# A change to a kernel

A Trainium2 kernel in raw Bass. Each change is traced through the code before it is run; then its result is given, and at the end why.

## The inputs

From the reference program:

~~~python
D_MODEL = 1024
BATCH = 1
SEQ = 1024
DEPTH = 1
CHUNK = 64
Q_BLOCK = 128
EPS = 1e-6
CONV_CH = D_MODEL
CONV_WIDTH = 31
MLA_HEADS = 8
QK_NOPE = 128
QK_ROPE = 64
V_DIM = 128
Q_LORA = D_MODEL // 4
KV_LORA = D_MODEL // 4
ROPE_THETA = 10000.0
PEER_HEADS = 8
PEER_KEYS = 128
PEER_EXPERTS = PEER_KEYS * PEER_KEYS
PEER_QDIM = 256
PEER_TOPK = 16
TOKEN_BLOCK = 128
IN_SIZES = (CONV_CH, CONV_CH, Q_LORA, KV_LORA, QK_ROPE, D_MODEL, D_MODEL)
IN_COLS = sum(IN_SIZES)
IN_SPLITS = [int(i) for i in np.cumsum(IN_SIZES)[:-1]]
kernel_name = "hybrid_conformer_mla_peer_block"
_drawn_inputs = setup_inputs
def setup_inputs(seed: int = 0) -> dict:
    key = jax.random.key(seed)
    ks = jax.random.split(key, 24)
    def nrm(k, shape, scale):
        return jax.random.normal(k, shape, dtype=jnp.float32) * scale
    def gain(k, shape):
        return 1.0 + nrm(k, shape, 0.02)
    L = DEPTH
    return {
        "x": nrm(ks[0], (BATCH, SEQ, D_MODEL), 1.0),
        "norm_mix_g": gain(ks[1], (L, D_MODEL)),
        "w_in": nrm(ks[2], (L, D_MODEL, IN_COLS), D_MODEL ** -0.5),
        "b_gate": nrm(ks[3], (L, 2, D_MODEL), 0.02),
        "conv_dw": nrm(ks[4], (L, CONV_WIDTH, CONV_CH), CONV_WIDTH ** -0.5),
        "conv_dw_b": nrm(ks[5], (L, CONV_CH), 0.02),
        "conv_ln_g": gain(ks[6], (L, CONV_CH)),
        "conv_ln_b": nrm(ks[7], (L, CONV_CH), 0.02),
        "conv_w_pw": nrm(ks[8], (L, CONV_CH, D_MODEL), CONV_CH ** -0.5),
        "q_norm_g": gain(ks[9], (L, Q_LORA)),
        "w_q_up": nrm(ks[10], (L, Q_LORA, MLA_HEADS * (QK_NOPE + QK_ROPE)), Q_LORA ** -0.5),
        "kv_norm_g": gain(ks[11], (L, KV_LORA)),
        "w_kv_up": nrm(ks[12], (L, KV_LORA, MLA_HEADS * (QK_NOPE + V_DIM)), KV_LORA ** -0.5),
        "mla_w_o": nrm(ks[13], (L, MLA_HEADS * V_DIM, D_MODEL), (MLA_HEADS * V_DIM) ** -0.5),
        "w_out": nrm(ks[14], (L, D_MODEL, D_MODEL), D_MODEL ** -0.5),
        "norm_ffn_g": gain(ks[15], (L, D_MODEL)),
        "peer_w_q": nrm(ks[16], (L, D_MODEL, PEER_HEADS * PEER_QDIM), D_MODEL ** -0.5),
        "peer_sub_keys": nrm(ks[17], (L, PEER_HEADS, 2, PEER_KEYS, PEER_QDIM // 2), (PEER_QDIM // 2) ** -0.5),
        "peer_u": nrm(ks[18], (L, PEER_EXPERTS, D_MODEL), D_MODEL ** -0.5),
        "peer_v": nrm(ks[19], (L, PEER_EXPERTS, D_MODEL), D_MODEL ** -0.5),
        "norm_final_g": gain(ks[20], (D_MODEL,)),
    }
def setup_inputs(seed=0):
    import zlib
    import numpy as np
    out = dict(_drawn_inputs(seed))
    spreads = {}
    factors = {'norm_mix_g': 6.937,
     'b_gate': 8.0,
     'conv_dw_b': 4.627,
     'conv_ln_g': 7.296,
     'conv_ln_b': 8.0,
     'q_norm_g': 8.0,
     'kv_norm_g': 8.0,
     'norm_ffn_g': 8.0,
     'peer_w_q': 3.954,
     'peer_sub_keys': 3.959,
     'peer_u': 4.358,
     'peer_v': 3.944,
     'norm_final_g': 2.951}
    for name, (base, spread) in spreads.items():
        noise = np.random.default_rng([zlib.crc32(name.encode()), seed]).standard_normal(out[name].shape)
        drawn = base * np.exp(spread * noise) if base else spread * noise
        out[name] = __import__('jax').numpy.asarray(drawn.astype(out[name].dtype))
    for name, factor in factors.items():
        out[name] = (out[name] * factor).astype(out[name].dtype)
    return out
~~~

## The kernel

This version passes the check below. Parts that the changes do not touch are left out, as marked.

~~~python
import math
import numpy as np
P = 128
D = 1024
T = 1024
KC = D // P
HALF = 512
TAPS = 31
HEADS = 8
NOPE, ROPE, VDIM = 128, 64, 128
LORA = 256
LC = LORA // P
QT = T // P
CHUNK = 64
# ... lines 15 to 18 left out
SCALE = 1.0 / math.sqrt(NOPE + ROPE)
THETA = 10000.0
W_LATENT = 0
W_GLU = 5
W_GATE = W_GLU + 16
W_MLAOUT = W_GATE + 16
# ... lines 25 to 39 stand in the diff
J_OUT = J_CONVOUT + 8
J_NORM_H = J_OUT + 8
J_ROUTER = J_NORM_H + 1
R_JOBS = 8
R_QUERY, R_SCORE, R_HIDDEN = 0, 3, (2, 5, 6, 7)
J_SEL = J_ROUTER + 8 * R_JOBS
J_G = J_SEL + 3
G_TOK = 8
G_BATCH = 64
G_BLOCKS = T // G_BATCH
G_JOBS = 20
GROUP = 2
# ... lines 52 to 59 left out
V_GMIX, V_BM, V_BC, V_DWB, V_LNG, V_LNB, V_QG, V_KG, V_GFFN, V_GFIN = 0, 8, 16, 24, 32, 40, 48, 50, 52, 60
V_DW = 68
V_COLS = V_DW + KC * TAPS
def build(nc, xT, wproj, whead, keysT, uT, vtab, vecs, tables, rotary, outT):
    import concourse.bass as bass
    from concourse import mybir
    f32, f32r, u32 = mybir.dt.float32, mybir.dt.float32r, mybir.dt.uint32
    ALU, ACT, AX = mybir.AluOpType, mybir.ActivationFunctionType, mybir.AxisListType
    mm = nc.tensor.matmul
    base = (nc.sbuf_base + 31) // 32 * 32
    def at(name, shape, kib, dt=f32):
        return nc.alloc_sbuf_tensor_at(name, shape, dt, offset=base + int(kib * 1024))
    in_hi = at("in_hi", [P, KC, T], 0, f32r)
    in_lo = at("in_lo", [P, KC, T], 32, f32r)
    act = at("act", [P, KC, T], 0)
# ... lines 75 to 90 stand in the diff
    w2_lo = at("w2_lo", [P, 2, KC, P], 153, f32r)
    wring = at("wring", [P, 4, KC, P], 129)
    latent = at("latent", [P, 4, T], 145)
    k_rope = at("k_rope", [ROPE, T], 161)
    rot = at("rot", [P, T], 165)
    rstd = at("rstd", [P, T], 169)
# ... lines 97 to 103 stand in the diff
    expsum = at("expsum", [P, 2], 204.625)
    spare = at("spare", [P, 32], 204.75)
    ones, ident, iota = tabs[:, 0, :], tabs[:, 1, :], tabs[:, 2, :]
    x_hi = at("x_hi", [P, KC, T], 32, f32r)
    x_lo = at("x_lo", [P, KC, T], 64, f32r)
# ... lines 109 to 147 left out
    ahead_lo = at("ahead_lo", [P, 2, KC, P], 16, f32r)
    ahead_out = at("ahead_out", [P, 2, T], 24)
    g_dram = nc.dram_tensor("g_dram", [G_BLOCKS, P, P * G_BATCH], f32).ap()
    h_dram = nc.dram_tensor("h_dram", [P, KC, T], f32).ap()
    gate_dram = nc.dram_tensor("gate_dram", [16, P, T], f32).ap()
# ... lines 153 to 161 stand in the diff
        centred=1, ln_ready=1, silu_ready=1, y_hi_ready=1, y_split=1, merged_ready=1, m_hi_ready=1, m_split=1, h_ready=1,
        xn_ready=1, xhi_ready=1, xlo_ready=1, wq_hi_ready=1, wq_split=1,
        shifted_ready=1, weight_exp=1, sel_ready=1, selT_ready=1, hot_ready=1,
        a_ready=1, a_hi_ready=1, a_split=1, u_hi_ready=1, u_split=1, v_hi_ready=1, v_split=1,
        final_ready=1, dve_step=1)
    S = {}
    for name, n in names.items():
        made = [nc.alloc_semaphore(f"{name}{k}" if n > 1 else name) for k in range(n)]
        S[name] = made if n > 1 else made[0]
    job_done, slot_free = S["job_done"], S["slot_free"]
    def wait_job(eng, j):
        eng.wait_ge(job_done, j + 1)
    def wait_slot(eng, j, rounds=0):
        eng.wait_ge(slot_free[j % 4], rounds + j // 4)
    def wait_read(eng, j, rounds=0):
        eng.wait_ge(slot_free[j % 4], rounds + (j // 4 + 1))
    def flat(ap):
        return ap.rearrange("p a b -> p (a b)")
# ... lines 180 to 185 left out
    def _(sp):
        sp.dma_start(vec[:], vecs).then_inc(S["consts_in"], 16)
        sp.dma_start(tabs[:], tables).then_inc(S["consts_in"], 16)
        sp.dma_start(rot[:], rotary).then_inc(S["consts_in"], 16)
        for k in range(4):
            sp.dma_start(raw[:, 2 * k:2 * k + 2, :], xT[:, 2 * k:2 * k + 2, :]).then_inc(S["x_in"][k], 16)
            sp.dma_start(flat(wring[:, k]), wproj[k]).then_inc(S["w_in"][k], 16)
        def load_w(w, i=0):
            sp.dma_start(flat(wring[:, w % 4]), wproj[i * 4 + w]).then_inc(S["w_in"][w % 4], 16)
# ... lines 195 to 201 stand in the diff
        for w in range(24, W_GATE + 6):
            next_w(w)
        def gate_store(k, i=0, more=True):
            wait_read(sp, J_GATE + k, i)
            sp.dma_start(gate_dram[i * 4 + k], gate[:, k % 2]).then_inc(S["gate_out"][k % 2], 16)
            if more:
                next_w(W_GATE + k + 6, i)
        with sp.Fori(0, 3) as i:
            for k in range(4):
                gate_store(k, i)
        for k in range(12, 16):
            gate_store(k, more=k < 14)
        def load_gate(n, i=0):
            sp.dma_start(gate[:, n % 2], gate_dram[i * 4 + n]).then_inc(S["gate_in"][n % 2], 16)
        for k in range(2):
# ... lines 217 to 224 stand in the diff
                sp.wait_ge(S["gate_used"], i * 4 + m - 1)
                load_gate(m, i)
        for m in range(4):
            branch_loads(m)
        with sp.Fori(0, 3) as i:
# ... lines 230 to 234 left out
        for k in range(4):
            sp.dma_start(act[:, 2 * k:2 * k + 2, :], xT[:, 2 * k:2 * k + 2, :]).then_inc(S["x_again"][k], 16)
# ... lines 237 to 239 left out
        sp.dma_start(keys[:], keysT).then_inc(S["keys_in"], 16)
        sp.wait_ge(S["xn_ready"], 2 * KC)
        sp.dma_start(h_dram, act[:]).then_inc(S["h_out"], 16)
        sp.wait_ge(S["h_out"], 16)
        def load_ahead(n, i=0, step=0):
            sp.dma_start(flat(ahead_raw[:, n % 2]), uT[i * step + n]).then_inc(S["u_in"][n % 2], 16)
        def tile_ahead(n, j, i=0, step=0, jstep=0, more=True, between=None):
# ... lines 247 to 252 left out
            sp.dma_start(ahead_dram[i * step + n], ahead_out[:, n % 2]).then_inc(S["ahead_out"][n % 2], 16)
        load_ahead(0)
        load_ahead(1)
        def router_loads(i, h, more_w=True):
            if more_w:
                for k in range(2):
                    sp.wait_ge(S["wq_split"], i * 4 + (2 * h + k + 1))
                    load_w(W_ROUTER + 4 + 2 * h + k, i)
# ... lines 261 to 267 left out
        def g_loads(i, last=False):
            for q in range(4):
                def g_store():
                    wait_read(sp, J_G + 5 * q + 3, i * (G_JOBS // 4))
                    sp.dma_start(g_dram[i * 2 + q // 2],
                                 gblock[:, q // 2].rearrange("p a t -> p (a t)")).then_inc(S["g_out"][q // 2], 16)
# ... lines 274 to 278 left out
        for k in range(2):
            sp.wait_ge(S["g_out"][k], 16 * G_BLOCKS // 2)
            sp.wait_ge(S["ahead_out"][k], 16 * AHEAD // 2)
        def load_u(e, k):
            sp.dma_start(flat(u_raw[:, k]), uT[e]).then_inc(S["u_in"][k], 16)
        def load_v(e, k):
            sp.dma_start(v_raw[:, k], vtab[e]).then_inc(S["v_in"][k], 16)
        def load_g(g, k):
            cols = g_dram.rearrange("b p (g c) -> g p b c", c=GROUP * G_BATCH)
            sp.dma_start(g_raw[:, k], cols[g]).then_inc(S["g_in"][k], 16)
        def ahead_loads(s, k, first=False):
# ... lines 290 to 296 left out
            for n in range(GROUP):
                if not first:
                    sp.wait_ge(S["a_split"], s * 4 + 2 * k - 1 + n)
                sp.dma_start(hidden[:, n], ahead_dram[s * 4 + (2 * k + n)]).then_inc(S["hid_in"][n], 16)
        ahead_loads(0, 0, first=True)
        sp.dma_start(act[:], h_dram).then_inc(S["h_in"], 16)
# ... lines 303 to 329 left out
        for c in range(KC):
            sp.wait_ge(S["final_ready"], c + 1)
            sp.dma_start(outT[:, c, :], act[:, c, :]).then_inc(S["y_out"], 16)
        sp.wait_ge(S["y_out"], 16 * KC)
    @block.tensor
    def _(pe):
# ... lines 336 to 340 left out
        def project(j, w, in_hi, in_lo, i=0, by_chunk=None):
# ... lines 342 to 344 left out
            for half in range(2):
                cols = slice(half * HALF, (half + 1) * HALF)
# ... lines 347 to 351 left out
            last.then_inc(job_done, 1)
        def ones_sum(j, tiles):
            if j >= 4:
                wait_slot(pe, j)
            for n, (sem, value, tile, after) in enumerate(tiles):
                pe.wait_ge(sem, value)
                for half in range(2):
                    cols = slice(half * HALF, (half + 1) * HALF)
                    last = mm(ps[:, j % 4, cols], ones, tile[:, cols], start=n == 0, stop=n == len(tiles) - 1,
# ... lines 361 to 363 left out
            if tiles[-1][3] is None:
                last.then_inc(job_done, 1)
            else:
                pe.wait_ge(tiles[-1][3], used["sq"])
                pe.nop().then_inc(job_done, 1)
        def square_tiles(n):
            first = used["sq"]
            used["sq"] += n
            return [(S["sq_ready"], k + 1, squares[:, k % 2, :], S["sq_used"]) for k in range(first, first + n)]
        pe.wait_ge(S["consts_in"], 48)
        ones_sum(J_NORM_X, square_tiles(KC))
        for k in range(5):
# ... lines 376 to 380 left out
            for half in range(2):
                cols = slice(half * HALF, (half + 1) * HALF)
                for c in range(KC):
                    if k == 0 and half == 0:
                        pe.wait_ge(S["xlo_ready"], c + 1)
                    last = three_passes(ps[:, j % 4, cols], hi[:, c, :], lo[:, c, :], in_hi[:, c, cols],
                                        in_lo[:, c, cols], c == 0, c == KC - 1)
            last.then_inc(job_done, 1)
        ones_sum(J_NORM_Q, square_tiles(LC))
        ones_sum(J_NORM_KV, square_tiles(LC))
# ... lines 391 to 452 stand in the diff
        for c in range(4, KC):
            project(J_MLAOUT + c + 1, W_MLAOUT + c, in_hi, in_lo)
        with pe.Fori(0, 2) as i:
            for k in range(4):
                project(J_CONVOUT + k, W_CONVOUT + k, in_hi, in_lo, i, S["y_split"] if k == 0 else None)
        with pe.Fori(0, 2) as i:
# ... lines 459 to 461 left out
        def hidden_half(j, hi, lo, half):
            cols = slice(half * HALF, (half + 1) * HALF)
            for c in range(KC):
                last = three_passes(ps[:, j % 4, cols], hi[:, c, :], lo[:, c, :],
                                    x_hi[:, c, cols], x_lo[:, c, cols], c == 0, c == KC - 1)
            return last
        pe.wait_ge(S["xlo_ready"], 2 * KC)
        pe.wait_ge(S["keys_in"], 16)
        with pe.Fori(0, HEADS) as h:
            def queries(k):
# ... lines 472 to 474 left out
                for half in range(2):
                    last = hidden_half(j, wq_hi[:, k], wq_lo[:, k], half)
                last.then_inc(job_done, 1)
            def key_scores(k):
# ... lines 479 to 481 left out
                for t in range(QT):
                    last = mm(ps[:, j % 4, t * P:(t + 1) * P], query[:, k, t * P:(t + 1) * P],
                              keys[:, bass.ds(h * 2 + k, 1), :].rearrange("p a k -> p (a k)"), start=True, stop=True)
                last.then_inc(job_done, 1)
            def hidden_ahead(m):
# ... lines 487 to 491 left out
                last.then_inc(job_done, 1)
# ... lines 493 to 500 left out
        pe.wait_ge(S["sel_ready"], HEADS)
        for n in range(3):
# ... lines 503 to 506 left out
            last.then_inc(job_done, 1)
        with pe.Fori(0, G_BLOCKS // 2) as i:
            for q in range(4):
                def g_job(r):
# ... lines 511 to 516 left out
                    last.then_inc(job_done, 1)
# ... lines 518 to 525 left out
                hidden_half(j, ahead_hi[:, q % 2], ahead_lo[:, q % 2], 1).then_inc(job_done, 1)
        def hidden_job(j, s, e):
            wait_slot(pe, j, s * 5)
            hidden_half(j, u_hi[:, e], u_lo[:, e], 0)
            hidden_half(j, u_hi[:, e], u_lo[:, e], 1).then_inc(job_done, 1)
        def value_job(j, rounds, hi, lo, place, c):
            wait_slot(pe, j, rounds)
            for half in range(2):
                cols = slice(half * HALF, (half + 1) * HALF)
# ... lines 535 to 539 left out
        def expert_step(s, k, has_next=True):
# ... lines 541 to 566 left out
    def _(sc):
        fn = nc.scalar.activation
        count = {"sq": 0, "rstd": 0}
        def square(tile):
            n = count["sq"]
            count["sq"] += 1
            if n >= 2:
                sc.wait_ge(S["sq_used"], n - 1)
            fn(squares[:, n % 2, :], tile, ACT.Square).then_inc(S["sq_ready"], 1)
        def root():
            count["rstd"] += 1
            sc.wait_ge(S["var_ready"], count["rstd"])
            fn(rstd[:], rstd[:], ACT.Sqrt).then_inc(S["rstd_ready"], 1)
        def w_hi_copy(w, i=0):
            sc.wait_ge(S["w_in"][w % 4], i * 16 + (w // 4 + 1) * 16)
            fn(flat(w_split_place(w)[0]), flat(wring[:, w % 4]), ACT.Copy).then_inc(S["w_hi_ready"], 1)
        def normed_hi(hi, first):
            for c in range(KC):
                sc.wait_ge(S["xn_ready"], first + c + 1)
                fn(hi[:, c, :], gate[:, c % 2, :], ACT.Copy).then_inc(S["xhi_ready"], 1)
        for c in range(KC):
            if c % 2 == 0:
                sc.wait_ge(S["x_in"][c // 2], 16)
# ... lines 590 to 594 left out
        sc.wait_ge(S["consts_in"], 48)
        for k in range(5):
# ... lines 597 to 599 left out
            if k < 4:
                square(ps[:, j % 4, :])
                fn(latent[:, k, :], ps[:, j % 4, :], ACT.Copy).then_inc(slot_free[j % 4], 1)
        root()
        root()
        with sc.Fori(0, 4) as i:
            for n in range(2):
# ... lines 607 to 609 left out
                fn(gate[:, n, :], ps[:, j % 4, :], ACT.Sigmoid).then_inc(slot_free[j % 4], 1)
                w_hi_copy(W_GLU + 2 * n + 2, i)
                wait_job(sc, i * 4 + (j + 1))
                fn(conv[:, bass.ds(i * 2 + n, 1), PAD:].rearrange("p a t -> p (a t)"), ps[:, (j + 1) % 4, :],
                   ACT.Copy).then_inc(slot_free[(j + 1) % 4], 1)
                w_hi_copy(W_GLU + 2 * n + 3, i)
        def gate_job(k, i=0, more=True):
            wait_job(sc, i * 4 + (J_GATE + k))
# ... lines 618 to 621 left out
            fn(gate[:, k % 2, :], ps[:, (J_GATE + k) % 4, :], ACT.Sigmoid,
               bias=vec[:, bass.ds(i * 4 + (V_BM + k), 1)]).then_inc(slot_free[(J_GATE + k) % 4], 1)
            if more:
                w_hi_copy(W_GATE + k + 2, i)
        for k in range(4):
            gate_job(k)
        with sc.Fori(0, 2) as i:
            for k in range(4, 8):
# ... lines 630 to 665 stand in the diff
            wait_job(sc, J_MLAOUT + c)
            w_hi_copy(W_MLAOUT + c + 2)
        def centred_square(c):
            sc.wait_ge(S["centred"], c + 1)
            square(conv[:, c, PAD:])
# ... lines 671 to 680 left out
        for c in range(KC):
            sc.wait_ge(S["ln_ready"], c + 1)
            fn(conv[:, c, PAD:], conv[:, c, PAD:], ACT.Silu, scale=vec[:, V_LNG + c:V_LNG + c + 1],
               bias=vec[:, V_LNB + c:V_LNB + c + 1]).then_inc(S["silu_ready"], 1)
# ... lines 685 to 688 left out
        for c in range(KC):
            fn(in_hi[:, c, :], conv[:, c, PAD:], ACT.Copy).then_inc(S["y_hi_ready"], 1)
            if c == 0:
                w_hi_copy(W_CONVOUT + 1)
        for c in range(KC):
# ... lines 694 to 696 left out
            fn(m_hi[:, c, :], merged[:, c, :], ACT.Copy).then_inc(S["m_hi_ready"], 1)
# ... lines 698 to 705 left out
        def split_wq(n, i=0):
            w = W_ROUTER + n
            sc.wait_ge(S["w_in"][w % 4], i * 16 + (w // 4 + 1) * 16)
            fn(flat(wq_hi[:, n % 2]), flat(wring[:, w % 4]), ACT.Copy).then_inc(S["wq_hi_ready"], 1)
        def ahead_hi_copy(e, i=0, step=0):
            sc.wait_ge(S["u_in"][e % 2], i * (8 * step) + (e // 2 + 1) * 16)
            fn(flat(ahead_hi[:, e % 2]), flat(ahead_raw[:, e % 2]), ACT.Copy).then_inc(S["u_hi_ready"], 1)
        def ahead_gelu(e, j, i=0, step=0, jstep=0, more=True):
            wait_job(sc, i * jstep + j)
            if e >= 2 or not isinstance(i, int):
                sc.wait_ge(S["ahead_out"][e % 2], i * (8 * step) + e // 2 * 16)
            fn(ahead_out[:, e % 2, :], ps[:, j % 4, :], ACT.Gelu_apprx_tanh).then_inc(slot_free[j % 4], 1)
            if more:
                ahead_hi_copy(e + 2, i, step)
        def router_head(i, h, more_w=True):
            for k in range(2):
                j = J_ROUTER + R_JOBS * h + R_QUERY + k
                wait_job(sc, i * (2 * R_JOBS) + j)
                fn(query[:, k, :], ps[:, j % 4, :], ACT.Copy).then_inc(slot_free[j % 4], 1)
# ... lines 725 to 729 left out
            fn(weight[:], shifted[:], ACT.Exp).then_inc(S["weight_exp"], 1)
# ... lines 731 to 741 left out
        for n in range(3):
            j = J_SEL + n
            wait_job(sc, j)
            fn(selT[:, n, :], ps[:, j % 4, :], ACT.Copy).then_inc(slot_free[j % 4], 1)
        def g_blocks(i, first=False, last=False):
            for q in range(4):
                b = q // 2
                if q % 2 == 0 and not first:
                    sc.wait_ge(S["g_out"][b], i * 16)
                for r in range(4):
                    j = J_G + 5 * q + r
                    wait_job(sc, i * G_JOBS + j)
                    tok = slice(G_TOK * (4 * (q % 2) + r), G_TOK * (4 * (q % 2) + r + 1))
# ... lines 755 to 757 left out
        g_blocks(0, first=True)
# ... lines 759 to 785 left out
        def expert_step(s, k, has_next=True, more_u=True):
# ... lines 787 to 863 left out
    def _(v):
        dv = nc.vector
        step = S["dve_step"]
        chain = {"base": 0, "n": 0}
        def link(ins, back=0):
            ins.then_inc(step, 1)
            chain["n"] += 1
            v.wait_ge(step, chain["base"] + (chain["n"] - back))
        def enter_loop(i, per):
            chain["base"] = i * per
            return chain["n"] + per
        def leave_loop(end, per, rounds):
            assert chain["n"] == end, (chain["n"], end)
            chain["base"] = 0
            chain["n"] += per * (rounds - 1)
        count = {"norm": 0}
        def rstd_of(j, width):
            wait_job(v, j)
            dv.tensor_scalar(rstd[:], ps[:, j % 4, :], 1.0 / width, EPS, ALU.mult, ALU.add).then_inc(slot_free[j % 4], 1)
            wait_read(v, j)
            dv.reciprocal(rstd[:], rstd[:]).then_inc(S["var_ready"], 1)
            count["norm"] += 1
            v.wait_ge(S["rstd_ready"], count["norm"])
        v.wait_ge(S["consts_in"], 48)
        def normed_split(src, gain, lo, hi, first):
            for c in range(KC):
                if c >= 2:
                    v.wait_ge(S["xlo_ready"], first + c - 1)
                dv.scalar_tensor_tensor(gate[:, c % 2, :], src[:, c, :], vec[:, gain + c:gain + c + 1], rstd[:],
                                        ALU.mult, ALU.mult).then_inc(S["xn_ready"], 1)
# ... lines 894 to 896 left out
            v.wait_ge(S["xlo_ready"], first + KC)
        def lo_sub(lo, hi, first, c):
            v.wait_ge(S["xhi_ready"], first + c + 1)
            v.wait_ge(S["xn_ready"], first + c + 1)
            dv.tensor_tensor(lo[:, c, :], gate[:, c % 2, :], hi[:, c, :], ALU.subtract).then_inc(S["xlo_ready"], 1)
        for k in range(4):
            v.wait_ge(S["x_in"][k], 16)
        rstd_of(J_NORM_X, D)
        normed_split(raw, V_GMIX, in_lo, in_hi, 0)
        v.nop().then_inc(S["u_ready"], 2)
        link(dv.memset(conv[:, :, 0:PAD], 0.0))
        j = J_LATENT + 4
        wait_job(v, j)
        dv.tensor_tensor(conv_sum[0:ROPE, 0, :], ps[0:ROPE, j % 4, :], rot[0:ROPE, :], ALU.mult)
        dv.tensor_tensor(conv_sum[0:ROPE, 1, :], ps[ROPE:P, j % 4, :], rot[ROPE:P, :],
                         ALU.mult).then_inc(slot_free[j % 4], 1)
        wait_read(v, j)
        dv.tensor_tensor(k_rope[:], conv_sum[0:ROPE, 0, :], conv_sum[0:ROPE, 1, :],
                         ALU.add).then_inc(S["krope_ready"], 1)
        for lat, (j, g) in enumerate(((J_NORM_Q, V_QG), (J_NORM_KV, V_KG))):
            rstd_of(j, LORA)
            for c in range(LC):
                dv.scalar_tensor_tensor(latent[:, 2 * lat + c, :], latent[:, 2 * lat + c, :], vec[:, g + c:g + c + 1],
                                        rstd[:], ALU.mult, ALU.mult).then_inc(S["lat_normed"], 1)
            v.wait_ge(S["lat_normed"], 2 * lat + 2)
        with v.Fori(0, 4) as i:
            end = enter_loop(i, 2 * TAPS)
            v.wait_ge(S["u_ready"], i * 2 + 4)
            def tile(n, k):
                return conv[:, bass.ds(i * 2 + n, 1), k:k + T].rearrange("p a t -> p (a t)")
            def tap(n, k):
                return vec[:, bass.ds(i * (2 * TAPS) + (V_DW + n * TAPS + k), 1)]
            for k in range(TAPS):
                for n in range(2):
                    if k == 0:
                        ins = dv.tensor_scalar(conv_sum[:, n, :], tile(n, 0), tap(n, 0),
                                               vec[:, bass.ds(i * 2 + (V_DWB + n), 1)], ALU.mult, ALU.add)
                    else:
                        out = tile(n, PAD) if k == PAD else conv_sum[:, n, :]
                        ins = dv.scalar_tensor_tensor(out, tile(n, k), tap(n, k), conv_sum[:, n, :],
                                                      ALU.mult, ALU.add)
                    link(ins, back=1)
# ... lines 939 to 976 stand in the diff
            j = J_MLAOUT + c + (c >= 4)
            wait_gate(c)
            wait_job(v, j)
            dv.tensor_tensor(merged[:, c, :], ps[:, j % 4, :], gate[:, c % 2, :],
                             ALU.mult).then_inc(slot_free[j % 4], 1)
            wait_read(v, j)
            v.nop().then_inc(S["gate_used"], 1)
        wait_job(v, J_LN_MEAN)
        dv.tensor_scalar(rstd[:], ps[:, J_LN_MEAN % 4, :], 1.0 / D, None,
                         ALU.mult).then_inc(slot_free[J_LN_MEAN % 4], 1)
        wait_read(v, J_LN_MEAN)
        for c in range(KC):
            dv.tensor_tensor(conv[:, c, PAD:], conv[:, c, PAD:], rstd[:], ALU.subtract).then_inc(S["centred"], 1)
# ... lines 990 to 992 left out
        for c in range(KC):
            dv.tensor_tensor(conv[:, c, PAD:], conv[:, c, PAD:], rstd[:], ALU.mult).then_inc(S["ln_ready"], 1)
        for c in range(4, KC):
            mla_branch(c)
        for c in range(KC):
            v.wait_ge(S["y_hi_ready"], c + 1)
            dv.tensor_tensor(in_lo[:, c, :], conv[:, c, PAD:], in_hi[:, c, :], ALU.subtract).then_inc(S["y_split"], 1)
        v.wait_ge(S["y_split"], KC)
        for c in range(KC):
# ... lines 1002 to 1004 left out
            dv.tensor_tensor(gate[:, c % 2, :], ps[:, j % 4, :], gate[:, c % 2, :],
                             ALU.mult).then_inc(slot_free[j % 4], 1)
            wait_read(v, j)
            dv.tensor_tensor(merged[:, c, :], merged[:, c, :], gate[:, c % 2, :],
                             ALU.add).then_inc(S["merged_ready"], 1)
            v.wait_ge(S["merged_ready"], c + 1)
            v.nop().then_inc(S["gate_used"], 1)
            v.wait_ge(S["m_hi_ready"], c + 1)
            dv.tensor_tensor(m_lo[:, c, :], merged[:, c, :], m_hi[:, c, :], ALU.subtract).then_inc(S["m_split"], 1)
        for c in range(KC):
            j = J_OUT + c
            v.wait_ge(S["x_again"][c // 2], 16)
            wait_job(v, j)
            dv.tensor_tensor(act[:, c, :], ps[:, j % 4, :], act[:, c, :], ALU.add).then_inc(slot_free[j % 4], 1)
            wait_read(v, j)
            v.nop().then_inc(S["h_ready"], 1)
# ... lines 1021 to 1031 left out
        with v.Fori(0, HEADS) as h:
            end = enter_loop(h, 25)
            for k in range(2):
                j = J_ROUTER + R_SCORE + k
                wait_job(v, h * R_JOBS + j)
                scores = [ps[:, j % 4, t * P:(t + 1) * P] for t in range(QT)]
# ... lines 1038 to 1047 left out
                v.nop().then_inc(slot_free[j % 4], 1)
# ... lines 1049 to 1098 left out
        with v.Fori(0, G_BLOCKS // 2) as i:
            for q in range(4):
                for r in range(4):
                    wait_job(v, i * G_JOBS + (J_G + 5 * q + r - (2 if r >= 2 else 3)))
                    for t in range(G_TOK):
                        tok = bass.ds(i * (2 * G_BATCH) + ((4 * q + r) * G_TOK + t), 1)
# ... lines 1105 to 1126 left out
        def a_lo_sub(s, e, slot):
            v.wait_ge(S["a_hi_ready"], s * 4 + e + 1)
            dv.tensor_tensor(a_lo[:, slot, e % 2, :], hidden[:, e % 2, :], a_hi[:, slot, e % 2, :],
                             ALU.subtract).then_inc(S["a_split"], 1)
        def expert_step(s, k, has_next=True, more_u=True, before=STEP_JOBS):
# ... lines 1132 to 1143 left out
        def accumulate(s, j, rounds, before):
            for c in range(KC):
# ... lines 1146 to 1148 left out
                dv.tensor_tensor(act[:, c, :], ps[:, (j + c) % 4, :], act[:, c, :],
                                 ALU.add).then_inc(slot_free[(j + c) % 4], 1)
# ... lines 1151 to 1159 left out
        v.wait_ge(S["h_in"], 16)
# ... lines 1161 to 1180 left out
        expert_step(GROUPS // 2 - 1, 1, has_next=False, before=KC)
        rstd_of(J_NORM_OUT, D)
        for c in range(KC):
            dv.scalar_tensor_tensor(act[:, c, :], act[:, c, :], vec[:, V_GFIN + c:V_GFIN + c + 1], rstd[:],
                                    ALU.mult, ALU.mult).then_inc(S["final_ready"], 1)
    block_cm.__exit__(None, None, None)
def kernel(**inputs):
# ... lines 1188 to 1191 left out
    def column_tiles(w):
        k, n = w.shape
        return w.reshape(k // P, P, n // P, P).transpose(2, 1, 0, 3).reshape(n // P, P, k)
    w_in = a["w_in"][0]
    glu_a, glu_b = w_in[:, 0:D], w_in[:, D:2 * D]
    at = 2 * D
    q_lat, kv_lat = w_in[:, at:at + LORA], w_in[:, at + LORA:at + 2 * LORA]
    at += 2 * LORA
    rope = w_in[:, at:at + ROPE]
    at += ROPE
    gate_c, gate_m = w_in[:, at:at + D], w_in[:, at + D:at + 2 * D]
    def swapped(w):
        return np.concatenate([w[:, ROPE // 2:], w[:, :ROPE // 2]], axis=1)
    def in_pairs(first, second):
        return np.stack([column_tiles(first), column_tiles(second)], axis=1).reshape(16, P, D)
    wproj = np.concatenate([
        column_tiles(q_lat), column_tiles(kv_lat), column_tiles(np.concatenate([rope, swapped(rope)], axis=1)),
        in_pairs(glu_b, glu_a), column_tiles(gate_m), column_tiles(gate_c), column_tiles(a["mla_w_o"][0]),
        column_tiles(a["conv_w_pw"][0]),
        column_tiles(a["w_out"][0]), column_tiles(a["peer_w_q"][0])])
    heads = []
    for h in range(HEADS):
# ... lines 1214 to 1220 stand in the diff
    def cols(x):
        return x.reshape(-1, P).T
    dw = a["conv_dw"][0].reshape(TAPS, KC, P).transpose(2, 1, 0).reshape(P, KC * TAPS)
    vecs = np.concatenate([cols(a["norm_mix_g"][0]), cols(a["b_gate"][0, 1]), cols(a["b_gate"][0, 0]),
                           cols(a["conv_dw_b"][0]), cols(a["conv_ln_g"][0]), cols(a["conv_ln_b"][0]),
                           cols(a["q_norm_g"][0]), cols(a["kv_norm_g"][0]), cols(a["norm_ffn_g"][0]),
                           cols(a["norm_final_g"]), dw], axis=1)
    tables = np.stack([np.ones((P, P)), np.eye(P), np.broadcast_to(np.arange(P), (P, P))], axis=1).astype(np.float32)
    freq = np.float32(THETA) ** (-np.arange(0, ROPE, 2, dtype=np.float32) / np.float32(ROPE))
    angle = freq[:, None] * np.arange(T, dtype=np.float32)[None, :]
    rotary = np.concatenate([np.cos(angle), np.cos(angle), -np.sin(angle), np.sin(angle)]).astype(np.float32)
    arrays = dict(xT=a["x"][0].T.reshape(KC, P, T).transpose(1, 0, 2), wproj=wproj, whead=np.stack(heads),
# ... lines 1233 to 1235 left out
    args = [nc.dram_tensor(k, x.shape, mybir.dt.float32, kind="ExternalInput").ap() for k, x in arrays.items()]
    args.append(nc.dram_tensor("outT", (P, KC, T), mybir.dt.float32, kind="ExternalOutput").ap())
    build(nc, *args)
    got = run_bass_kernel_spmd(nc, [arrays], core_ids=[0]).results[0]["outT"]
    return np.ascontiguousarray(got.transpose(2, 1, 0).reshape(1, T, D))
~~~

## The check

Each version is built for the chip and then run in the instruction-level simulator with its race detector on. The run must end, and the outputs must be finite and agree with the reference within bounds. A version can fail by a data race, a semaphore race, a deadlock, NaN or inf, wrong values, a read of memory that it has not written, or a refusal by the build. The simulator fills memory that was never written with NaN and refuses most reads of bytes that still belong to an earlier tile. The race detector takes semaphore waits and drains, with what follows from them, as order. Queue order serves between TensorE's matmuls and transposes, except in the row-tile case below; on another engine it does not order a compute instruction's write after an earlier compute instruction's read, whatever the distance. It also counts as data races, when nothing orders them, two engines on one PSUM bank and 32-partition quadrant, reads included; two matmuls from different row tiles of one tiling mode into one bank and quadrant; and two Pool instructions in which different Q7 cores both read or both write the same 16 partitions, the cores being counted from each operand's start partition. A wait on an engine's compute instruction covers its earlier compute instructions. Most reads of SBUF or PSUM bytes last written under another tensor's name are refused, padding included.

## Change 1, to the kernel above

~~~diff
--- before.py
+++ after.py
@@ -25,15 +25,13 @@
 W_CONVOUT = W_MLAOUT + 8
 W_OUT = W_CONVOUT + 8
 W_ROUTER = W_OUT + 8
-W_JOBS = W_ROUTER + 16
 J_NORM_X = 0
 J_LATENT = 1
 J_NORM_Q = 6
 J_NORM_KV = 7
 J_GLU = 8
 J_GATE = J_GLU + 16
-J_HEAD = J_GATE + 16
-J_LN_MEAN = J_HEAD + 4 * HEADS
+J_LN_MEAN = J_GATE + 16
 J_MLAOUT = J_LN_MEAN + 1
 J_LN_VAR = J_MLAOUT + 4
 J_CONVOUT = J_LN_VAR + 5
@@ -75,16 +73,18 @@
     raw = at("raw", [P, KC, T], 64)
     PAD = TAPS - 1
     conv = at("conv", [P, KC, PAD + T], 64)
-    turned = (at("turned_a", [ROPE, T], 99), at("turned_b", [ROPE, T], 177))
     merged = at("merged", [P, KC, T], 97)
     m_hi = at("m_hi", [P, KC, T], 64, f32r)
     m_lo = at("m_lo", [P, KC, T], 97, f32r)
-    q_rope = at("q_rope", [ROPE, T], 169)
-    q_nope = at("q_nope", [P, T], 173)
-    k_nope = at("k_nope", [P, T], 105)
-    v_head = at("v_head", [P, QT, VDIM], 109)
+    q_nope = at("q_nope", [P, 2, T], 97)
+    k_nope = at("k_nope", [P, 2, T], 105)
     probs = at("probs", [P, 2, T], 113)
     probsT = at("probsT", [P, 2, QT, P], 121)
+    turned = at("turned", [ROPE, 2, HALF], 169)
+    q_rope = at("q_rope", [ROPE, 2, T], 173)
+    v_head = at("v_head", [P, 2, QT, VDIM], 189)
+    hw_q = at("hw_q", [P, LC, 2 * P], 197.5)
+    hw_kv = at("hw_kv", [P, LC, 2 * P], 199.5)
     w1_hi = at("w1_hi", [P, 2, KC, P], 113, f32r)
     w1_lo = at("w1_lo", [P, 2, KC, P], 121, f32r)
     w2_hi = at("w2_hi", [P, 2, KC, P], 145, f32r)
@@ -97,7 +97,6 @@
     squares = at("squares", [P, 2, T], 173)
     gate = at("gate", [P, 2, T], 181)
     conv_sum = at("conv_sum", [P, 2, T], 189)
-    hwring = at("hwring", [P, LC, 512], 197.5)
     tabs = at("tabs", [P, 3, P], 201.5)
     vec = at("vec", [P, V_COLS], 203)
     negmax = at("negmax", [P, 2], 204.5)
@@ -153,9 +152,9 @@
     ahead_dram = nc.dram_tensor("ahead_dram", [AHEAD, P, T], f32).ap()
     ps = nc.alloc_psum_tensor("ps", [P, 4, T], f32)
     names = dict(
-        consts_in=1, x_in=4, x_again=4, w_in=4, hw_in=1, keys_in=1, u_in=2, v_in=2, g_in=2, g_out=2, y_out=1, h_out=1, h_in=1, ahead_out=2, hid_in=2,
+        consts_in=1, x_in=4, x_again=4, w_in=4, hw_q_in=1, hw_kv_in=1, unit_done=1, unit_read=1, q_rope_ready=1, keys_in=1, u_in=2, v_in=2, g_in=2, g_out=2, y_out=1, h_out=1, h_in=1, ahead_out=2, hid_in=2,
         job_done=1, slot_free=4,
-        sq_ready=1, sq_used=1, var_ready=1, rstd_ready=1, act_ready=1,
+        sq_ready=1, sq_used=1, var_ready=1, rstd_ready=1,
         lat_normed=1, krope_ready=1,
         w_hi_ready=1, w_split=1, gate_out=2, gate_in=2, gate_used=1, u_ready=1, conv_ready=1,
         s_ready=1, max_ready=1, exp_ready=1, p_ready=1, pt_ready=1, pt_copied=1, pv_done=1, o_copied=1, o_split=1,
@@ -195,7 +194,8 @@
         def next_w(w, i=0):
             sp.wait_ge(S["w_split"], i * 4 + (w - 3))
             load_w(w, i)
-        sp.dma_start(flat(hwring[:]), whead[0]).then_inc(S["hw_in"], 16)
+        sp.dma_start(flat(hw_q[:]), whead[0, 0]).then_inc(S["hw_q_in"], 16)
+        sp.dma_start(flat(hw_kv[:]), whead[0, 1]).then_inc(S["hw_kv_in"], 16)
         with sp.Fori(0, 5) as i:
             for w in range(4, 8):
                 next_w(w, i)
@@ -217,8 +217,10 @@
             sp.wait_ge(S["gate_out"][k], 16 * 8)
             load_gate(k)
         with sp.Fori(1, HEADS) as h:
-            wait_job(sp, h * 4 + (J_HEAD - 1))
-            sp.dma_start(flat(hwring[:]), whead[h]).then_inc(S["hw_in"], 16)
+            sp.wait_ge(S["unit_done"], h * 8 - 4)
+            sp.dma_start(flat(hw_q[:]), whead[h, 0]).then_inc(S["hw_q_in"], 16)
+            sp.wait_ge(S["unit_done"], h * 8)
+            sp.dma_start(flat(hw_kv[:]), whead[h, 1]).then_inc(S["hw_kv_in"], 16)
         def branch_loads(m, i=0):
             next_w(W_MLAOUT + 4 + m, i)
             if m >= 2:
@@ -391,62 +393,78 @@
         with pe.Fori(0, 8) as i:
             for k in range(4):
                 project(J_GLU + k, W_GLU + k, in_hi, in_lo, i)
+        unit_bank, out_bank = ps[:, 3, 0:HALF], ps[:, 3, HALF:T]
+        def unit(s, par, u, wait_free=True):
+            if wait_free:
+                pe.wait_ge(S["unit_read"], s * 16 + (par * 8 + u))
+            if u == 0:
+                pe.wait_ge(S["hw_q_in"], s * 32 + (par + 1) * 16)
+            if u == 4:
+                pe.wait_ge(S["hw_kv_in"], s * 32 + (par + 1) * 16)
+            half = u % 2
+            if u < 6:
+                w, first, tile = ((hw_q, P, 0), (hw_q, 0, 0), (hw_kv, 0, 2))[u // 2]
+                for c in range(LC):
+                    last = mm(unit_bank, w[:, c, first:first + P], latent[:, tile + c, half * HALF:(half + 1) * HALF],
+                              start=c == 0, stop=c == LC - 1)
+            else:
+                for t in range(QT // 2):
+                    tok = slice(half * HALF + t * P, half * HALF + (t + 1) * P)
+                    for c in range(LC):
+                        last = mm(unit_bank[:, t * P:(t + 1) * P], latent[:, 2 + c, tok], hw_kv[:, c, P:2 * P],
+                                  start=c == 0, stop=c == LC - 1)
+            last.then_inc(S["unit_done"], 1)
+        def scores(s, par, i):
+            if i == 0:
+                pe.wait_ge(S["unit_read"], s * 16 + (par * 8 + 6))
+                pe.wait_ge(S["q_rope_ready"], s * 4 + (par * 2 + 2))
+            rows = slice(i * P, (i + 1) * P)
+            width = (i + 1) * P
+            for c0 in range(0, width, HALF):
+                cols = slice(c0, min(width, c0 + HALF))
+                mm(ps[:, i % 2, cols], q_nope[:, par, rows], k_nope[:, par, cols], start=True, stop=False)
+                last = mm(ps[:, i % 2, cols], q_rope[:, par, rows], k_rope[:, cols], start=False, stop=True)
+            last.then_inc(S["s_ready"], 1)
+        def attention_step(s, par, i, has_next=True):
+            n = s * 16 + (par * 8 + i)
+            pe.wait_ge(S["p_ready"], n + 1)
+            pe.wait_ge(S["pt_copied"], n + 1)
+            for b in range(i + 1):
+                last = nc.tensor.transpose(ps[:, 2, b * P:(b + 1) * P], probs[:, i % 2, b * P:(b + 1) * P], ident)
+            last.then_inc(S["pt_ready"], 1)
+            following = (s, 1) if par == 0 else (s + 1, 0)
+            if i + 2 < QT:
+                scores(s, par, i + 2)
+            elif has_next:
+                scores(*following, i + 2 - QT)
+            if has_next:
+                unit(*following, i)
+            if i == 0:
+                pe.wait_ge(S["unit_read"], s * 16 + (par * 8 + 8))
+            if i % 4 == 0:
+                pe.wait_ge(S["o_split"], s * 4 + (par * 2 + i // 4 + 1))
+            pe.wait_ge(S["pt_copied"], n + 2)
+            for b in range(i + 1):
+                last = mm(out_bank[:, (i % 4) * P:(i % 4 + 1) * P], v_head[:, par, b, :], probsT[:, i % 2, b, :],
+                          start=b == 0, stop=b == i)
+            last.then_inc(S["pv_done"], 1)
         pe.wait_ge(S["lat_normed"], 4)
         pe.wait_ge(S["krope_ready"], 1)
-        with pe.Fori(0, HEADS) as h:
-            pe.wait_ge(S["hw_in"], h * 16 + 16)
-            for k, (first, tile) in enumerate(((0, 0), (128, 0), (256, 2))):
-                j = J_HEAD + k
-                wait_slot(pe, j, h)
-                for half in range(2):
-                    cols = slice(half * HALF, (half + 1) * HALF)
-                    for c in range(LC):
-                        last = mm(ps[:, j % 4, cols], hwring[:, c, first:first + P], latent[:, tile + c, cols],
-                                  start=c == 0, stop=c == LC - 1)
-                last.then_inc(job_done, 1)
-            j = J_HEAD + 3
-            wait_slot(pe, j, h)
-            pe.wait_ge(S["o_split"], h + 1)
-            for t in range(QT):
-                for c in range(LC):
-                    last = mm(ps[:, j % 4, t * P:(t + 1) * P], latent[:, 2 + c, t * P:(t + 1) * P],
-                              hwring[:, c, 384:512], start=c == 0, stop=c == LC - 1)
-            last.then_inc(job_done, 1)
-            for k in range(3):
-                wait_read(pe, J_HEAD + k, h)
-            def scores(i):
-                rows = slice(i * P, (i + 1) * P)
-                width = (i + 1) * P
-                for c0 in range(0, width, HALF):
-                    cols = slice(c0, min(width, c0 + HALF))
-                    mm(ps[:, i % 2, cols], q_nope[:, rows], k_nope[:, cols], start=True, stop=False)
-                    last = mm(ps[:, i % 2, cols], q_rope[:, rows], k_rope[:, cols], start=False, stop=True)
-                last.then_inc(S["s_ready"], 1)
-            def transposes(i):
-                pe.wait_ge(S["p_ready"], h * QT + i + 1)
-                pe.wait_ge(S["pt_copied"], h * QT + i + 1)
-                for b in range(i + 1):
-                    last = nc.tensor.transpose(ps[:, 2, b * P:(b + 1) * P], probs[:, i % 2, b * P:(b + 1) * P], ident)
-                last.then_inc(S["pt_ready"], 1)
-            def values(i):
-                pe.wait_ge(S["pt_copied"], h * QT + i + 2)
-                for b in range(i + 1):
-                    last = mm(ps[:, 3, i * P:(i + 1) * P], v_head[:, b, :], probsT[:, i % 2, b, :],
-                              start=b == 0, stop=b == i)
-                last.then_inc(S["pv_done"], 1)
-            scores(0)
-            scores(1)
-            transposes(0)
-            scores(2)
-            wait_read(pe, J_HEAD + 3, h)
-            values(0)
-            for i in range(1, QT):
-                transposes(i)
-                if i + 2 < QT:
-                    scores(i + 2)
-                values(i)
+        for j in range(J_LN_MEAN - 4, J_LN_MEAN):
+            wait_read(pe, j)
+        for u in range(8):
+            unit(0, 0, u, wait_free=u > 0)
+        scores(0, 0, 0)
+        scores(0, 0, 1)
+        with pe.Fori(0, HEADS // 2 - 1) as s:
+            for par in range(2):
+                for i in range(QT):
+                    attention_step(s, par, i)
+        for par in range(2):
+            for i in range(QT):
+                attention_step(HEADS // 2 - 1, par, i, has_next=par == 0)
         ones_sum(J_LN_MEAN, [(S["conv_ready"], KC, conv[:, c, PAD:], None) for c in range(KC)])
-        pe.wait_ge(S["o_split"], HEADS + 1)
+        pe.wait_ge(S["o_split"], 2 * HEADS + 1)
         for c in range(4):
             project(J_MLAOUT + c, W_MLAOUT + c, in_hi, in_lo)
         ones_sum(J_LN_VAR, square_tiles(KC))
@@ -630,36 +648,56 @@
                 gate_job(k, i)
         for k in range(12, 16):
             gate_job(k, more=k < 14)
+        def unit_copy(s, par, u):
+            if u < 2:
+                return
+            sc.wait_ge(S["unit_done"], s * 16 + (par * 8 + u + 1))
+            half = slice((u % 2) * HALF, (u % 2 + 1) * HALF)
+            out = (q_nope[:, par, half], k_nope[:, par, half],
+                   v_head[:, par, (u % 2) * 4:(u % 2 + 1) * 4, :].rearrange("p t v -> p (t v)"))[u // 2 - 1]
+            fn(out, ps[:, 3, 0:HALF], ACT.Copy, scale=SCALE if u < 4 else 1.0).then_inc(S["unit_read"], 1)
+        def exps(s, par, i):
+            n = s * 16 + (par * 8 + i)
+            sc.wait_ge(S["max_ready"], n + 1)
+            if i >= 2 or par or not isinstance(s, int):
+                sc.wait_ge(S["pt_ready"], n - 1)
+            width = (i + 1) * P
+            fn(probs[:, i % 2, 0:width], ps[:, i % 2, 0:width], ACT.Exp, bias=negmax[:, i % 2:i % 2 + 1],
+               accum_out=expsum[:, i % 2:i % 2 + 1]).then_inc(S["exp_ready"], 1)
+        def attention_step(s, par, i, has_next=True):
+            n = s * 16 + (par * 8 + i)
+            following = (s, 1) if par == 0 else (s + 1, 0)
+            if i + 1 < QT:
+                exps(s, par, i + 1)
+            elif has_next:
+                exps(*following, 0)
+            sc.wait_ge(S["pt_ready"], n + 1)
+            width = (i + 1) * P
+            fn(probsT[:, i % 2, 0:i + 1, :].rearrange("p b k -> p (b k)"), ps[:, 2, 0:width],
+               ACT.Copy).then_inc(S["pt_copied"], 1)
+            if has_next:
+                unit_copy(*following, i)
+            if i % 4 == 3:
+                sc.wait_ge(S["pv_done"], n + 1)
+                cols = slice((i // 4) * HALF, (i // 4 + 1) * HALF)
+                fn(in_hi[:, bass.ds(s * 2 + par, 1), cols].rearrange("p a t -> p (a t)"), ps[:, 3, HALF:T],
+                   ACT.Copy).then_inc(S["o_copied"], 1)
         sc.nop().then_inc(S["pt_copied"], 1)
-        with sc.Fori(0, HEADS) as h:
-            wait_job(sc, h * 4 + J_HEAD)
-            fn(q_nope[:], ps[:, 0, :], ACT.Copy, scale=SCALE).then_inc(slot_free[0], 1)
-            wait_job(sc, h * 4 + (J_HEAD + 2))
-            fn(k_nope[:], ps[:, 2, :], ACT.Copy).then_inc(slot_free[2], 1)
-            wait_job(sc, h * 4 + (J_HEAD + 3))
-            fn(v_head[:].rearrange("p t v -> p (t v)"), ps[:, 3, :], ACT.Copy).then_inc(slot_free[3], 1)
-            def exps(i):
-                sc.wait_ge(S["max_ready"], h * QT + i + 1)
-                if i >= 2:
-                    sc.wait_ge(S["pt_ready"], h * QT + i - 1)
-                width = (i + 1) * P
-                fn(probs[:, i % 2, 0:width], ps[:, i % 2, 0:width], ACT.Exp, bias=negmax[:, i % 2:i % 2 + 1],
-                   accum_out=expsum[:, i % 2:i % 2 + 1]).then_inc(S["exp_ready"], 1)
-            def copy_probsT(i):
-                sc.wait_ge(S["pt_ready"], h * QT + i + 1)
-                if i >= 2:
-                    sc.wait_ge(S["pv_done"], h * QT + i - 1)
-                width = (i + 1) * P
-                fn(probsT[:, i % 2, 0:i + 1, :].rearrange("p b k -> p (b k)"), ps[:, 2, 0:width],
-                   ACT.Copy).then_inc(S["pt_copied"], 1)
-            exps(0)
+        for u in range(8):
+            if u == 6:
+                sc.wait_ge(S["conv_ready"], KC)
+            unit_copy(0, 0, u)
+        exps(0, 0, 0)
+        for par in range(2):
             for i in range(QT):
-                if i + 1 < QT:
-                    exps(i + 1)
-                copy_probsT(i)
-            sc.wait_ge(S["pv_done"], h * QT + QT)
-            fn(in_hi[:, bass.ds(h, 1), :].rearrange("p a t -> p (a t)"), ps[:, 3, :],
-               ACT.Copy).then_inc(S["o_copied"], 1)
+                attention_step(0, par, i)
+        with sc.Fori(1, HEADS // 2 - 1) as s:
+            for par in range(2):
+                for i in range(QT):
+                    attention_step(s, par, i)
+        for par in range(2):
+            for i in range(QT):
+                attention_step(HEADS // 2 - 1, par, i, has_next=par == 0)
         w_hi_copy(W_MLAOUT)
         w_hi_copy(W_MLAOUT + 1)
         for c in range(3):
@@ -939,38 +977,56 @@
             v.wait_ge(step, chain["base"] + chain["n"])
             v.nop().then_inc(S["conv_ready"], 2)
         leave_loop(end, 2 * TAPS, 4)
-        v.nop().then_inc(S["o_split"], 1)
-        with v.Fori(0, HEADS) as h:
-            end = enter_loop(h, 2 + QT * 2)
-            wait_job(v, h * 4 + (J_HEAD + 1))
+        def turn(s, par, u):
+            v.wait_ge(S["unit_done"], s * 16 + (par * 8 + u + 1))
+            half = slice(u * HALF, (u + 1) * HALF)
             for n in range(2):
                 part = slice(n * ROPE, (n + 1) * ROPE)
-                ins = dv.scalar_tensor_tensor(turned[n][:], ps[part, 1, :], SCALE, rot[part, :], ALU.mult, ALU.mult)
+                ins = dv.scalar_tensor_tensor(turned[:, n, :], ps[part, 3, 0:HALF], SCALE, rot[part, half],
+                                              ALU.mult, ALU.mult)
             link(ins)
-            link(dv.tensor_tensor(q_rope[:], turned[0][:], turned[1][:], ALU.add))
-            v.nop().then_inc(slot_free[1], 1)
-            def row_max(i):
-                width = (i + 1) * P
-                v.wait_ge(S["s_ready"], h * QT + i + 1)
-                link(dv.memset(ps[0:CHUNK, i % 2, width - CHUNK:width], -1e30))
-                dv.tensor_reduce(negmax[:, i % 2:i % 2 + 1], ps[:, i % 2, 0:width], AX.X, ALU.max,
-                                 negate=True).then_inc(S["max_ready"], 1)
-            def normalise(i):
-                width = (i + 1) * P
-                v.wait_ge(S["exp_ready"], h * QT + i + 1)
-                link(dv.reciprocal(expsum[:, i % 2:i % 2 + 1], expsum[:, i % 2:i % 2 + 1]))
-                dv.tensor_scalar(probs[:, i % 2, 0:width], probs[:, i % 2, 0:width], expsum[:, i % 2:i % 2 + 1],
-                                 None, ALU.mult).then_inc(S["p_ready"], 1)
-            row_max(0)
+            v.nop().then_inc(S["unit_read"], 1)
+            dv.tensor_tensor(q_rope[:, par, half], turned[:, 0, :], turned[:, 1, :],
+                             ALU.add).then_inc(S["q_rope_ready"], 1)
+            v.wait_ge(S["q_rope_ready"], s * 4 + (par * 2 + u + 1))
+        def row_max(s, par, i):
+            width = (i + 1) * P
+            v.wait_ge(S["s_ready"], s * 16 + (par * 8 + i + 1))
+            link(dv.memset(ps[0:CHUNK, i % 2, width - CHUNK:width], -1e30))
+            dv.tensor_reduce(negmax[:, i % 2:i % 2 + 1], ps[:, i % 2, 0:width], AX.X, ALU.max,
+                             negate=True).then_inc(S["max_ready"], 1)
+        def attention_step(s, par, i, has_next=True):
+            following = (s, 1) if par == 0 else (s + 1, 0)
+            if i + 1 < QT:
+                row_max(s, par, i + 1)
+            elif has_next:
+                row_max(*following, 0)
+            width = (i + 1) * P
+            v.wait_ge(S["exp_ready"], s * 16 + (par * 8 + i + 1))
+            link(dv.reciprocal(expsum[:, i % 2:i % 2 + 1], expsum[:, i % 2:i % 2 + 1]))
+            dv.tensor_scalar(probs[:, i % 2, 0:width], probs[:, i % 2, 0:width], expsum[:, i % 2:i % 2 + 1],
+                             None, ALU.mult).then_inc(S["p_ready"], 1)
+            if has_next and i < 2:
+                turn(*following, i)
+            if i % 4 == 3:
+                v.wait_ge(S["o_copied"], s * 4 + (par * 2 + i // 4 + 1))
+                cols = slice((i // 4) * HALF, (i // 4 + 1) * HALF)
+                out = [x[:, bass.ds(s * 2 + par, 1), cols].rearrange("p a t -> p (a t)") for x in (in_lo, in_hi)]
+                dv.tensor_tensor(out[0], ps[:, 3, HALF:T], out[1], ALU.subtract).then_inc(S["o_split"], 1)
+        v.nop().then_inc(S["o_split"], 1)
+        turn(0, 0, 0)
+        turn(0, 0, 1)
+        row_max(0, 0, 0)
+        per = 4 * QT + 4
+        with v.Fori(0, HEADS // 2 - 1) as s:
+            end = enter_loop(s, per)
+            for par in range(2):
+                for i in range(QT):
+                    attention_step(s, par, i)
+        leave_loop(end, per, HEADS // 2 - 1)
+        for par in range(2):
             for i in range(QT):
-                if i + 1 < QT:
-                    row_max(i + 1)
-                normalise(i)
-            v.wait_ge(S["o_copied"], h + 1)
-            dv.tensor_tensor(in_lo[:, bass.ds(h, 1), :].rearrange("p a t -> p (a t)"), ps[:, 3, :],
-                             in_hi[:, bass.ds(h, 1), :].rearrange("p a t -> p (a t)"),
-                             ALU.subtract).then_inc(S["o_split"], 1)
-        leave_loop(end, 2 + QT * 2, HEADS)
+                attention_step(HEADS // 2 - 1, par, i, has_next=par == 0)
         def wait_gate(n):
             v.wait_ge(S["gate_in"][n % 2], (n // 2 + 1) * 16)
         def mla_branch(c):
@@ -1214,7 +1270,7 @@
         q = a["w_q_up"][0][:, h * (NOPE + ROPE):(h + 1) * (NOPE + ROPE)]
         kv = a["w_kv_up"][0][:, h * (NOPE + VDIM):(h + 1) * (NOPE + VDIM)]
         w = np.concatenate([q[:, :NOPE], q[:, NOPE:], swapped(q[:, NOPE:]), kv], axis=1)
-        heads.append(w.reshape(LC, P, 512).transpose(1, 0, 2).reshape(P, LC * 512))
+        heads.append(w.reshape(LC, P, 2, 2 * P).transpose(2, 1, 0, 3).reshape(2, P, LC * 2 * P))
     keysT = a["peer_sub_keys"][0].transpose(3, 0, 1, 2).reshape(P, 16, KEYS)
     uT = a["peer_u"][0].reshape(EXPERT_TILES, P, KC, P).transpose(0, 3, 2, 1).reshape(EXPERT_TILES, P, D)
     vtab = a["peer_v"][0].reshape(EXPERT_TILES, P, D)
~~~

### Trace

1. The hunks in order.
- Constants: `J_HEAD` and its 32 jobs go, so `J_LN_MEAN` falls from 72 to 40. `W_JOBS` goes.
- Buffers: `q_nope`, `k_nope`, `q_rope` and `v_head` become two deep. `turned` becomes one tensor at 169, and `hw_q`/`hw_kv` replace `hwring`.
- Semaphores: `hw_q_in`, `hw_kv_in`, `unit_done`, `unit_read` and `q_rope_ready` arrive. `hw_in` and `act_ready` go.
- SP: split weight loads, paced by `unit_done`.
- PE: `unit`, `scores` and `attention_step`. Bank 6 serves units (`ps[:,3,0:512]`) and bank 7 the output.
- ACT: `unit_copy`, `exps`, copies of half a head.
- DVE: `turn`, `row_max`, normalise, half-head subtraction.
- Host: `whead` becomes [8, 2, P, 512].

2. Job numbers. The old heads used 32 jobs, 8 per slot, and gave 8 `slot_free` increments per slot. Both disappear together. 72 and 40 are both 0 mod 4, so later slots stay the same. `wait_slot(J_LN_MEAN)` asks `slot_free[0]` for 10, which jobs 0, 4, ..., 36 supply. Hidden uses of a removed name cannot be checked; the printed lines show none.

3. Space. In KiB: `q_nope` 97-105, `k_nope` 105-113, `probs` 113-121, `probsT` 121-129, `turned` 169-173, `q_rope` 173-181, `v_head` 189-197, `hw_q` 197.5-199.5, `hw_kv` 199.5-201.5, then `tabs`. `conv` ends at 64 + 33728/1024 = 96.94. Nothing live at the same time overlaps except by reuse over time:
- `v_head` lies over `conv_sum`. ACT has `if u == 6: sc.wait_ge(S["conv_ready"], KC)`, and DVE gives 4 × 2 = 8 after waiting for its chain. Closed.
- `turned` lies over `rstd`. The last latent scaling is awaited through `lat_normed`, and later `rstd` writes follow the `q_rope_ready` wait. Closed.
- `q_rope` lies over `squares`. PE's reads precede `unit_done`, which `turn` awaits; the next squares follow `centred`, after LN_MEAN's job. Closed.
- `probs`/`probsT` lie over `w1_hi`/`w1_lo`. ACT has already waited for every gate job.

4. Weights. The host reshape (2,128,2,256) transposed by (2,1,0,3) gives part, row, chunk, column. Part 0 holds nope 0:128 and rope plus swapped 128:256; part 1 holds k and v. Units 0-1 read `hw_q` at P, 2-3 at 0, 4-5 `hw_kv` at 0 with latent 2, and 6-7 `hw_kv[:, c, P:2 * P]`. Destinations by `u // 2 - 1` are q_nope, k_nope, v_head; SCALE applies for u < 4 and `turn` applies it to rope. Values match.

5. Weight loads. At h=1 SP waits 4, so units 0-3 have read `hw_q`; then 8 for `hw_kv`. At h=7 it waits 52 and 56. Head h=2s+par waits for 32s+16(par+1)=16(h+1), with one load in flight per semaphore. Full increments arrive before use. Closed.

6. Is `unit_read` a semaphore race, since DVE and ACT both increment it? Unit u waits for 8h+u, so unit u+1's `unit_done` exists only after unit u was read. The other engine waits for that `unit_done`. The increments are strictly ordered. DVE's nop follows `link(ins)`, which has waited for both PSUM reads, so the nop does not run ahead. Closed.

7. Prologue. `wait_read` on jobs 36-39 frees all slots. PE runs units 0-7 while DVE does `turn` 0, 1 and ACT units 2-7. `scores(0,0,0)` waits for `unit_read` 6 and `q_rope_ready` 2. Step 0 waits for 8 before reading `v_head`. No cycle.

8. Bank 6 against bank 7. Each slot is 4 KiB, two banks, so units and output never share one. The PSUM page of the Trainium skill makes collisions a matter of bank and quadrant. In bank 7, ACT copies after `pv_done`, DVE reads after `o_copied`, PE rewrites after `o_split`. Group g=2h+i//4 waits for g+1, with one initial increment; final count 17 equals `2 * HEADS + 1`. `start=b == 0` clears the bank's bits, but each column group finishes before the next. Closed.

9. Removed wait: `pv_done` before writing `probsT`. The copy for n waits `pt_ready` n+1; PE issues transposes n after values n-1, hence after values n-2, the last reader of that slot. The PE wait covers them. Closed.

10. `exps` skips `pt_ready` for an int s with par 0 and i < 2. `exps(1,0,0)` from the unrolled s=0 (n=16) and `exps(3,0,1)` in the tail (n=49) skip it although older transposes read that slot. For n=49 the reader is transposes 47. `scores(3,0,1)` is issued at step n=47 after those transposes; its `s_ready` 50 feeds `row_max`, whose `max_ready` 50 ACT awaits. For n=16, scores follow transposes 14 likewise. Ordered without the skipped wait.

11. Score slots and statistics. Scores i+2, or the next head's 0 and 1, follow `p_ready` n+1 into the same slot, so max, exp and normalise are finished. `expsum` is rewritten only after that chain, and `negmax` after DVE awaited `exp_ready` of n-2. Closed.

12. Double buffers. At step 2 ACT writes the other `q_nope`; its readers were the previous head's scores, earlier on PE than the awaited `unit_done`. The same covers `k_nope`, `v_head` (u=6, 7) and `q_rope`. `turned` is reused after its add was awaited. Legal operands: `turn` reads one PSUM and one SBUF tensor, both starting at the same partition.

13. Deadlock in a middle step, i=3: PE transposes, scores 5, unit 3 (needs unit 2, read by ACT in step 2), values. DVE does row_max 4, normalise 3, then waits `o_copied`. ACT does exps 4, copy, unit 3, then waits `pv_done`. PE needs nothing from DVE past normalise 3. At i=6 next scores need units 0-5, issued in steps 0-5 and read there. At i=7 the next score needs no later unit. No cycle.

14. DVE chain: per iteration 16 steps × 2 links plus 4 turns = 36 = `4 * QT + 4`. `leave_loop` adds 2 × 36 for three rounds. ACT runs s=0, then 1 and 2, then 3; PE and DVE run 0-2, then 3. Counts agree.

15. Exit. PE has awaited `p_ready`, `pt_copied` 129, all 64 unit reads and `o_split` 17 before MLAOUT reuses the slots. ACT writes `w2_hi` over `latent` only after the last `pv_done`. `merged` over `q_nope` and `probs` follows MLAOUT jobs. Closed.

16. No fault was found. The riskiest access is the unguarded `exps` into `probs` at n=49, closed by `scores(*following, i + 2 - QT)` coming after the transposes on PE, with `max_ready` behind it. The remaining risk lies in omitted lines that might use a removed name. The forecast is a pass.

Verdict before the run: it passes the check (chance of passing: 87 in 100).

### Result

The version passed the check.

## Why change 1 passed

A near version failed with a data race:

~~~text
RaceCondition: Single-core race (core 0)
WRITE(turned_61) without proper synchronization with prior op READ(turned_61) which is DVE instruction #281, but this WRITE is only synchronized with DVE instructions through #280.
Prior Instruction I-7910 : DVE TensorTensor out=[dt.float32@q_rope_62_set:[[2048, 64], [1, 512]]] in=[dt.float32@turned_61_set:[[1024, 64], [1, 512]], dt.float32@turned_61_set+512:[[1024, 64], [1, 512]]] op=AluOpType.add  update:S[q_rope_ready]++1
[cut]
~~~

From that version to this one:

~~~diff
--- before.py
+++ after.py
@@ -989,4 +989,5 @@
             dv.tensor_tensor(q_rope[:, par, half], turned[:, 0, :], turned[:, 1, :],
                              ALU.add).then_inc(S["q_rope_ready"], 1)
+            v.wait_ge(S["q_rope_ready"], s * 4 + (par * 2 + u + 1))
         def row_max(s, par, i):
             width = (i + 1) * P
~~~

The easiest place to break was the reuse of the single `turned` buffer on DVE. `turn` writes `turned[:, n, :]`, then adds both halves into `q_rope`; the next `turn` overwrites `turned`. Both accesses are on one engine, and by the check's stated rule queue order there does not order a write after an earlier read. `link(ins)` covers the multiplies and comes before the add, so it says nothing about the add's read.

The line that orders it is `v.wait_ge(S["q_rope_ready"], s * 4 + (par * 2 + u + 1))`, right after the add that increments that semaphore. Values run 1, 2 for head 0, then 3, 4 for the next, to 16 for the last.

The near version lacks exactly that line. Its message names the add, I-7910, as the prior READ of `turned_61` (DVE #281), and a later WRITE synchronized only through #280. The writing instruction is cut from the message, but the multiplies in `turn` are the only printed writes of `turned`, so it is a multiply of a following `turn`. PE's own wait on `q_rope_ready` comes in `scores`, for both halves of a head at once, so it does not hold DVE back between the first half's add and the second half's multiplies.

The message supplies the failure. Whether a chip would show damage is not run; the Trainium skill measures unwaited same-engine read-after-write on VectorE, not this write-after-read.

The trace in hindsight. Step 12 decided it: "`turned` is reused after its add was awaited", though without quoting the wait; step 3 used the same wait for `rstd`. Recounts hold for 36 DVE links per iteration, 64 unit reads and `o_split` 17. Step 15's `pt_copied` 129 is false: one initial increment and 64 copies (8 heads of 8 steps) make 65, which is also PE's last wait, `n + 2` at n=63.

Step 15 goes beyond the printed lines in "ACT writes `w2_hi` over `latent` only after the last `pv_done`": `latent` is last read by units 6 and 7 of the last head, which PE issues before its last values, but the printed lines do not show which copies use `w2_hi`. Its "`merged` over `q_nope` and `probs` follows MLAOUT jobs" is borne out by `wait_job(v, j)` in `mla_branch`. Step 2's doubt about hidden uses of a removed name is settled by the pass.

To carry over. When a change reuses one scratch buffer for successive halves on VectorE, check that the engine waits on the instruction that last reads the scratch, or on a later compute instruction of its own, or drains, before rewriting it; a wait on the earlier writes does not cover that read.
